# A change to a kernel

A Trainium2 kernel in Tile for eight cores. Each change is traced through the code before it is run; then its result is given, and at the end why.

## The inputs

From the reference program:

~~~python
D_MODEL = 1024
BATCH = 1
SEQ = 256
DEPTH = 1
DEC_BATCH = 1
DEC_SEQ = 1024
PAST_LEN = 128
N_GROUPS = 4
D_POOL = D_MODEL
D_CONV = D_MODEL
D_FNET = D_MODEL
G_POOL = D_POOL // N_GROUPS
G_FNET = D_FNET // N_GROUPS
POOL_WINDOWS = (2, 4, 8, 16)
CONV_WIDTH = 31
CONV_PAD = CONV_WIDTH // 2
D_FF = 4 * D_MODEL
D_PLE = 256
N_BRANCH = 3
D_IN = D_POOL + 2 * D_CONV + D_FNET + N_BRANCH * D_MODEL
SPLITS = (D_POOL, D_POOL + 2 * D_CONV, D_POOL + 2 * D_CONV + D_FNET)
EPS = 1e-6
kernel_name = "hybrid_pool_conv_fourier_encoder"
_first_inputs = setup_float32
_narrow_inputs = setup_float32
~~~

The reference program's inputs, by name, type and shape, before any split over the cores:

~~~text
x_prompt: bfloat16 [1, 256, 1024]
x_sample: bfloat16 [1, 1024, 1024]
p_prompt: bfloat16 [1, 1, 256, 256]
p_sample: bfloat16 [1, 1, 1024, 256]
norm_mix_g: bfloat16 [1, 1024]
w_in: bfloat16 [1, 1024, 7168]
b_gate: bfloat16 [1, 3072]
pool_w: bfloat16 [1, 4, 256, 256]
pool_scale: bfloat16 [1, 1024]
conv_w: bfloat16 [1, 31, 1024]
conv_b: bfloat16 [1, 1024]
conv_ln_g: bfloat16 [1, 1024]
conv_ln_b: bfloat16 [1, 1024]
conv_out_w: bfloat16 [1, 1024, 1024]
fnet_w: bfloat16 [1, 4, 256, 256]
w_o: bfloat16 [1, 1024, 1024]
norm_ff_g: bfloat16 [1, 1024]
w_ff1: bfloat16 [1, 1024, 4096]
w_ff2: bfloat16 [1, 4096, 1024]
norm_ple_g: bfloat16 [1, 1024]
w_ple_gate: bfloat16 [1, 1024, 1024]
w_ple_proj: bfloat16 [1, 256, 1024]
final_norm_g: bfloat16 [1024]
~~~

## The kernel

This version passes the check below.

~~~python
import numpy as np
import ml_dtypes
from concourse import mybir
import concourse.bass as bass
BF = mybir.dt.bfloat16
F32 = mybir.dt.float32
ACTF = mybir.ActivationFunctionType
ALU = mybir.AluOpType
A8 = ("core_a", "core_b", "hbm")
GROUPS = [list(range(8))]
EPS = 1e-6
NS, NP = 1024, 256
SPLITS = [(0, 112), (112, 160)]
def input_shard_spec():
    return {
        "p_prompt": (None, None, A8, None),
        "p_sample": (None, None, A8, None),
        "conv_w": (None, None, A8),
        "conv_b": (None, A8),
        "fnet_w": (None, ("core_a", "core_b"), None, None),
    }
def _tables():
    bf = ml_dtypes.bfloat16
    ident = np.zeros((128, 160), np.float32)
    ident[np.arange(128), np.arange(128)] = 1.0
    ident[np.arange(128), 128 + np.arange(128) % 32] = 1.0
    c = np.arange(256)
    ang = 2 * np.pi * ((c[:, None] * c[None, :]) % 256) / 256
    chan = np.stack([np.cos(ang), np.sin(ang)], axis=1) / 16.0
    def seq(n):
        half = n // 2
        t = np.arange(half)
        per = []
        for h in range(2):
            k = 2 * np.arange(half) + h
            a = 2 * np.pi * ((t[:, None] * k[None, :]) % n) / n
            per.append(np.stack([np.cos(a), -np.sin(a)], axis=1) / np.sqrt(n))
        return np.stack(per)
    core = np.zeros((8, 40), np.float32)
    for p in range(8):
        g, h = p // 2, p % 2
        w = 2 << g
        core[p, 0] = 1.0 / w
        core[p, 1] = 1.0 if h == 0 else -1.0
        t = np.arange(16)
        lo = np.maximum(t - w // 2, 0)
        core[p, 8:16] = (w / (t + w // 2 - 1 - lo + 1))[:8]
        e = np.arange(8)
        hi = np.minimum(e + w // 2 - 1, 7)
        core[p, 16:24] = w / (hi - (e - w // 2) + 1)
    return (ident.astype(bf), chan.astype(bf), seq(NS).astype(bf), seq(NP).astype(bf), core)
I32 = mybir.dt.int32
ET = mybir.EngineType
def kernel(tc, ins, outs):
    nc = tc.nc
    V, S, T, G = nc.vector, nc.scalar, nc.tensor, nc.gpsimd
    pid = nc.partition_id()
    grp, par = pid >> 1, pid & 1
    wh = nc.s_assert_within(1 << grp, 1, 8)
    t_id, t_chan, t_seq_s, t_seq_p, t_core = _tables()
    c_id = nc.inline_tensor(t_id, name="c_ident")
    c_chan = nc.inline_tensor(t_chan, name="c_chan")
    c_ss = nc.inline_tensor(t_seq_s, name="c_seqs")
    c_sp = nc.inline_tensor(t_seq_p, name="c_seqp")
    c_core = nc.inline_tensor(t_core, name="c_core")
    w_in = ins["w_in"][0]
    w_in_k = w_in.rearrange("(k p) n -> p k n", p=128)
    xs_d, xp_d = ins["x_sample"][0], ins["x_prompt"][0]
    SY = mybir.DependencyInfo(mybir.DependencyClass.Sync, mybir.DependencyReason.DATA)
    issued = []
    DEPTH = 3
    with (
        tc.manual_schedule(engines={ET.PE, ET.Activation, ET.DVE, ET.SP, ET.Pool}),
        tc.sbuf_pool(name="const", bufs=1) as cst,
        tc.sbuf_pool(name="wstream", bufs=8) as wst,
        tc.psum_pool(name="ps", bufs=6) as psp,
        tc.psum_pool(name="pst", bufs=2) as pst,
        tc.sbuf_pool(name="persist", bufs=1) as per,
    ):
        def load(out, src, throttle=True):
            i = nc.sync.dma_start(out=out, in_=src)
            if throttle:
                if len(issued) >= DEPTH:
                    tc.add_manual_dep(i.ins, issued[-DEPTH].ins.name, SY, reason="bounded prefetch")
                issued.append(i)
            return i
        idm = cst.tile([128, 160], BF, name="idm")
        ident = idm[:, 0:128]
        rowsA = cst.tile([40, 128], BF, name="rowsA")
        rowsB = cst.tile([64, 128], BF, name="rowsB")
        corec = cst.tile([128, 40], F32, name="corec")
        warm = cst.tile([128, 2], F32, name="warm")
        epsm = cst.tile([128, 4], F32, name="epsm")
        onesm = cst.tile([128, 128], BF, name="onesm")
        r8 = lambda name: ins[name][0].rearrange("(k p) -> k p", p=128)
        G.dma_start(out=idm[:], in_=c_id[:])
        S.dma_start(out=rowsA[0:8, :], in_=r8("norm_mix_g"))
        G.dma_start(out=rowsA[8:39, :], in_=ins["conv_w"][0])
        G.dma_start(out=rowsA[39:40, :], in_=ins["conv_b"][:])
        G.dma_start(out=corec[:], in_=c_core[bass.ds(pid, 1), :].broadcast_to([128, 40]))
        V.memset(warm[:], 0.0)
        S.activation(warm[:, 1:2], warm[:, 0:1], ACTF.Sigmoid)
        G.memset(epsm[:], -0.5)
        G.memset(onesm[:], 1.0 / 1024)
        chunks = {}
        def wload(key, src, pool=None, name="wchunk"):
            t = (pool or wst).tile([128, 8, 512], BF, name=name)
            for h in range(2):
                load(t[:, 4 * h:4 * h + 4, :], src[:, 4 * h:4 * h + 4, :])
            chunks[key] = t
        hT = per.tile([128, 8, 160], F32, name="hT")
        xg = per.tile([128, 8, 160], BF, name="xg")
        gates = per.tile([128, 24, 160], BF, name="gates")
        ppj = per.tile([128, 8, 160], BF, name="ppj")
        vA = per.tile([128, 40], F32, name="vA")
        vB = per.tile([128, 64], F32, name="vB")
        pT = per.tile([128, 2, 160], BF, name="pT")
        ppw = per.tile([128, 2, 1024], BF, name="ppw")
        plw = per.tile([128, 4, 2, 256], BF, name="plw")
        poolR = per.tile([128, 8, 160], BF, name="poolR")
        convR = per.tile([128, 8, 160], BF, name="convR")
        fR = per.tile([128, 8, 2, 80], BF, name="fR")
        vg = lambda k: vA[:, k:k + 1]
        vb = lambda i: vB[:, i:i + 1]
        kview = lambda name: ins[name][0].rearrange("(k p) n -> p k n", p=128)
        def gate_tiles(ms):
            for m3 in range(0, len(ms), 3):
                grp3 = ms[m3:m3 + 3]
                ps = psp.tile([128, 3, 160], F32, name="mm")
                for q, m in enumerate(grp3):
                    w = chunks[("g", m // 4)]
                    for k in range(8):
                        T.matmul(ps[:, q, :], lhsT=w[:, k, (m % 4) * 128:(m % 4) * 128 + 128], rhs=xg[:, k, :], start=(k == 0), stop=(k == 7))
                    S.activation(gates[:, m, :], ps[:, q, :], ACTF.Sigmoid, bias=vb(m))
        with tc.sbuf_pool(name="stage1", bufs=1) as s1:
            wfn = s1.tile([128, 8, 256], BF, name="wfn")
            wmix = s1.tile([128, 8, 3, 128], BF, name="wmix")
            xT = s1.tile([128, 8, 1280], BF, name="xT")
            xf = s1.tile([128, 8, 640], BF, name="xf")
            xq = [wst.tile([128, 4, 1024], BF, name="wchunk") for _ in range(3)]
            xt = [xq[i // 4][:, i % 4, :] for i in range(12)]
            fw = s1.tile([128, 2, 256], BF, name="fw")
            chm = s1.tile([128, 2, 2, 256], BF, name="chm")
            tsp = s1.tile([128, 2, 128], BF, name="tsp")
            tss = s1.tile([128, 4, 2, 512], BF, name="tss")
            po_s = s1.tile([128, 256], BF, name="po_s")
            po_p = s1.tile([32, 256], BF, name="po_p")
            poolS = s1.tile([128, 8, 160], BF, name="poolS")
            convS = s1.tile([128, 8, 160], BF, name="convS")
            fS = s1.tile([128, 8, 2, 80], BF, name="fS")
            def xload(i):
                src = xs_d[i * 128:(i + 1) * 128, :] if i < 8 else xp_d[(i - 8) * 128:(i - 7) * 128, :]
                load(xt[i], src, False)
            def mload(a):
                load(wmix[:, :, a, :], w_in_k[:, :, bass.ds((1024, 2048, 0)[a] + pid * 128, 128)], False)
            for i in range(4):
                xload(i)
            mload(1)
            mload(0)
            for i in range(4, 10):
                xload(i)
            mload(2)
            load(wfn[:], w_in_k[:, :, bass.ds(3072 + grp * 256, 256)])
            xo_s, xo_p = xt[10], xq[2][0:32, 3, :]
            load(xo_s, xs_d[bass.ds(pid * 128, 128), :])
            load(xo_p, xp_d[bass.ds(pid * 32, 32), :])
            for (r0, name, n) in ((0, "b_gate", 24), (24, "pool_scale", 8), (32, "conv_ln_g", 8), (40, "conv_ln_b", 8), (48, "norm_ff_g", 8), (56, "norm_ple_g", 8)):
                load(rowsB[r0:r0 + n, :], r8(name), False)
            load(fw[:], ins["fnet_w"][0, 0].rearrange("(k p) n -> p k n", p=128))
            load(chm[:], c_chan[:].rearrange("(k p) s n -> p k s n", p=128))
            load(po_s[:], ins["p_sample"][0, 0])
            load(po_p[:], ins["p_prompt"][0, 0])
            load(tss[:], c_ss[bass.ds(par, 1)][0].rearrange("(k p) s n -> p k s n", p=128))
            load(tsp[:], c_sp[bass.ds(par, 1)][0])
            for m in (4, 5, 0, 1, 2, 3):
                wload(("g", m), w_in_k[:, :, 4096 + m * 512:4096 + (m + 1) * 512])
            load(plw[:], ins["pool_w"][0].rearrange("g (k p) n -> p g k n", p=128))
            load(ppw[:], ins["w_ple_proj"][0].rearrange("(k p) n -> p k n", p=128))
            for m in range(2):
                wload(("co", m), kview("conv_out_w")[:, :, m * 512:(m + 1) * 512])
            for m in range(2):
                wload(("wo", m), kview("w_o")[:, :, m * 512:(m + 1) * 512])
            ss = s1.tile([128, 10], F32, name="ss")
            rs = s1.tile([128, 10], F32, name="rs")
            junk = s1.tile([128, 1024], BF, name="junk")
            sig = s1.tile([128, 1280], BF, name="sig")
            vpad = s1.tile([128, 1360], BF, name="vpad")
            upad = s1.tile([128, 1313], BF, name="upad")
            csum = s1.tile([128, 1313], F32, name="csum")
            mch = s1.tile([128, 2, 512], BF, name="mch")
            uf = s1.tile([128, 2, 640], BF, name="uf")
            vf = s1.tile([128, 5, 512], BF, name="vf")
            wp = s1.tile([128, 4, 8], BF, name="wp")
            dw = s1.tile([128, 32, 32], BF, name="dw")
            dd = s1.tile([128, 1280], F32, name="dd")
            RW = 1328
            rep = [s1.tile([128, RW], BF, name="rep%d" % r) for r in range(4)]
            def sq(i):
                S.activation(junk[:], xt[i], ACTF.Square, accum_out=ss[:, i:i + 1])
            def rsq(i, n):
                G.tensor_scalar(out=ss[:, i:i + n], in0=ss[:, i:i + n], scalar1=1.0 / 1024, scalar2=EPS, op0=ALU.mult, op1=ALU.add)
                G.tensor_tensor(out=rs[:, i:i + n], in0=ss[:, i:i + n], in1=epsm[:, 0:n], op=ALU.pow)
            def xmul(i):
                V.tensor_scalar(out=xt[i], in0=xt[i], scalar1=rs[:, i:i + 1], scalar2=None, op0=ALU.mult)
            tps = {}
            def xtr(i):
                tp = pst.tile([128, 8, 128], BF, name="tp")
                for k in range(8):
                    T.transpose(tp[:, k, :], xt[i][:, k * 128:(k + 1) * 128], ident)
                tps[i] = tp
            def xev(i):
                V.tensor_copy(xT[:, :, i * 128:(i + 1) * 128], tps.pop(i)[:])
            def mscale(a):
                for k in range(8):
                    G.tensor_scalar(out=wmix[:, k, a, :], in0=wmix[:, k, a, :], scalar1=vg(k), scalar2=None, op0=ALU.mult)
            def flip(i1, c0):
                S.activation(xf[:, :, c0:c0 + 128], xT[:, :, i1 * 128:(i1 + 1) * 128], ACTF.Copy, scale=corec[:, 1:2])
            def fold(i0, c0):
                G.tensor_tensor(out=xf[:, :, c0:c0 + 128], in0=xf[:, :, c0:c0 + 128], in1=xT[:, :, i0 * 128:(i0 + 1) * 128], op=ALU.add)
            def stage1(a, c0, n):
                ps = psp.tile([128, 512], F32, name="mm")
                for k in range(8):
                    T.matmul(ps[:, :n], lhsT=wmix[:, k, a, :], rhs=xT[:, k, c0:c0 + n], start=(k == 0), stop=(k == 7))
                return ps
            def fproj(c0, n):
                for cb in range(2):
                    ps = psp.tile([128, 512], F32, name="mm")
                    for k in range(8):
                        T.matmul(ps[:, :n], lhsT=wfn[:, k, cb * 128:(cb + 1) * 128], rhs=xf[:, k, c0:c0 + n], start=(k == 0), stop=(k == 7))
                    S.copy(uf[:, cb, c0:c0 + n], ps[:, :n])
            def repc(eng, r, j):
                d, s_ = rep[r][32 * j:32 * j + 32, :], vpad[32 * r:32 * r + 32, 8 * j:8 * j + RW]
                (S.copy if eng is S else eng.tensor_copy)(d, s_)
            vp = pst.tile([128, 128], BF, name="tp")
            T.transpose(vp[:, 0:40], rowsA[:], ident[:40, :40])
            V.tensor_copy(vA[:], vp[:, 0:40])
            V.memset(wp[:], 0.0)
            for r in range(4):
                for j in range(4):
                    nt = min(8, 31 - 8 * j)
                    V.tensor_copy(wp[32 * j:32 * j + 32, r, 0:nt], vA[32 * r:32 * r + 32, 8 + 8 * j:8 + 8 * j + nt])
            for (t, a, b) in ((vpad, 0, 15), (vpad, 1039, 1054), (vpad, 1310, 1360), (upad, 0, 9), (upad, 1033, 1049), (upad, 1305, 1313)):
                G.memset(t[:, a:b], 0.0)
            for i in range(10):
                sq(i)
            rsq(0, 2)
            mscale(1)
            rsq(2, 2)
            mscale(0)
            xmul(0)
            xtr(0)
            xmul(1)
            xtr(1)
            V.tensor_tensor(out=dw[:], in0=wp[:].rearrange("p r i -> p (r i)").unsqueeze(2).broadcast_to([128, 32, 32]),
                            in1=idm[:, 128:160].unsqueeze(1).broadcast_to([128, 32, 32]), op=ALU.mult)
            xev(0)
            xmul(2)
            xtr(2)
            xev(1)
            xmul(3)
            xtr(3)
            xev(2)
            rsq(4, 2)
            rsq(6, 2)
            xmul(4)
            xev(3)
            pg0 = stage1(1, 0, 512)
            xmul(5)
            xtr(4)
            xev(4)
            xtr(5)
            pa0 = stage1(0, 0, 512)
            xmul(6)
            xev(5)
            xtr(6)
            xmul(7)
            xev(6)
            xtr(7)
            xev(7)
            S.activation(sig[:, 0:512], pg0[:], ACTF.Sigmoid)
            V.tensor_tensor(out=vpad[:, 15:527], in0=pa0[:], in1=sig[:, 0:512], op=ALU.mult)
            rsq(8, 2)
            xmul(8)
            xmul(9)
            pg1 = stage1(1, 512, 512)
            xtr(8)
            xtr(9)
            xev(8)
            xev(9)
            pa1 = stage1(0, 512, 512)
            S.activation(sig[:, 512:1024], pg1[:], ACTF.Sigmoid)
            for i in range(4):
                flip(i + 4, 128 * i)
                fold(i, 128 * i)
                if i == 0:
                    mscale(2)
            for k in range(8):
                G.tensor_scalar(out=wfn[:, k, :], in0=wfn[:, k, :], scalar1=vg(k), scalar2=None, op0=ALU.mult)
            flip(9, 512)
            fold(8, 512)
            pg2 = stage1(1, 1024, 256)
            S.activation(sig[:, 1024:1280], pg2[:, :256], ACTF.Sigmoid)
            pa2 = stage1(0, 1024, 256)
            V.tensor_tensor(out=vpad[:, 527:1039], in0=pa1[:], in1=sig[:, 512:1024], op=ALU.mult)
            V.tensor_tensor(out=vpad[:, 1054:1310], in0=pa2[:, :256], in1=sig[:, 1024:1280], op=ALU.mult)
            for (d0, n, c0) in ((0, 128, pid * 128), (128, 32, pid * 32 + 1024)):
                G.tensor_tensor(out=xg[:, :, d0:d0 + n], in0=xT[:, :, bass.ds(c0, n)], in1=vA[:, 0:8].unsqueeze(2).broadcast_to([128, 8, n]), op=ALU.mult)
            pu0 = stage1(2, 0, 512)
            S.copy(upad[:, 9:521], pu0[:])
            repc(S, 3, 3)
            pu1 = stage1(2, 512, 512)
            S.copy(upad[:, 521:1033], pu1[:])
            pu2 = stage1(2, 1024, 256)
            S.copy(upad[:, 1049:1305], pu2[:, :256])
            repc(S, 2, 3)
            for r in range(4):
                for j in range(4):
                    if (r, j) not in ((3, 3), (2, 3)):
                        repc(V, r, j)
            for cb in range(2):
                pm = psp.tile([128, 512], F32, name="mm")
                for s in range(2):
                    for kb in range(2):
                        T.matmul(pm[:, s * 256:(s + 1) * 256], lhsT=chm[:, kb, s, cb * 128:(cb + 1) * 128], rhs=fw[:, kb, :],
                                 start=(kb == 0), stop=(kb == 1))
                S.copy(mch[:, cb, :], pm[:])
            fproj(0, 512)
            fproj(512, 128)
            V.tensor_tensor_scan(out=csum[:], data0=upad[:], data1=upad[:], initial=0.0, op0=ALU.add, op1=ALU.bypass)
            for (c0, n, base) in ((0, 1024, 9), (1024, 256, 1049)):
                V.tensor_tensor(out=dd[:, c0:c0 + n], in0=csum[:, bass.ds(wh + (base - 1), n)],
                                in1=csum[:, bass.ds((base - 1) - wh, n)], op=ALU.subtract)
                V.tensor_tensor(out=dd[:, c0:c0 + 8], in0=dd[:, c0:c0 + 8], in1=corec[:, 8:16], op=ALU.mult)
                V.tensor_tensor(out=dd[:, c0 + n - 8:c0 + n], in0=dd[:, c0 + n - 8:c0 + n], in1=corec[:, 16:24], op=ALU.mult)
                td = n // 8
                o0 = 0 if c0 == 0 else 128
                V.scalar_tensor_tensor(out=poolS[:, :, o0:o0 + td], in0=dd[:, c0:c0 + n].rearrange("p (j t) -> p j t", t=td),
                                       scalar=corec[:, 0:1], in1=upad[:, base:base + n].rearrange("p (j t) -> p j t", t=td),
                                       op0=ALU.mult, op1=ALU.subtract)
            with tc.collective(replica_groups=GROUPS, shared_outs=[poolR[:], convR[:], fR[:]], sems=3) as cc:
                def send(i, dst, src):
                    return cc.remote_dma_broadcast_einops(dst, src, remote_sem=cc.sems[i], rearrange="R p S f -> S p R f")
                i0 = send(0, poolR[:], poolS[:])
                for (b0, n) in ((0, 512), (512, 512), (1039, 256)):
                    ps = psp.tile([128, 512], F32, name="mm")
                    for i in range(8):
                        for r in range(4):
                            T.matmul(ps[32 * r:32 * r + 32, :n], lhsT=dw[:, r * 8 + i, :], rhs=rep[r][:, b0 + i:b0 + i + n],
                                     start=(i == 0), stop=(i == 7), tile_position=(0, 32 * r))
                    if n == 512:
                        j0 = b0 // 128
                        S.activation(convS[:, j0:j0 + 4, 0:128], ps[:].rearrange("p (j t) -> p j t", t=128), ACTF.Identity, bias=vA[:, 39:40])
                    else:
                        S.activation(convS[:, :, 128:160], ps[:, :256].rearrange("p (j t) -> p j t", t=32), ACTF.Identity, bias=vA[:, 39:40])
                i1 = send(1, convR[:], convS[:])
                for tb in range(5):
                    ps = psp.tile([128, 512], F32, name="mm")
                    for cb in range(2):
                        T.matmul(ps[:], lhsT=uf[:, cb, tb * 128:(tb + 1) * 128], rhs=mch[:, cb, :], start=(cb == 0), stop=(cb == 1))
                    if tb % 2 == 0:
                        V.tensor_copy(vf[:, tb, :], ps[:])
                    else:
                        S.copy(vf[:, tb, :], ps[:])
                tp = pst.tile([128, 8, 128], BF, name="tp")
                for k in range(8):
                    T.transpose(tp[:, k, :], xo_s[:, k * 128:(k + 1) * 128], ident)
                S.copy(hT[:, :, 0:128], tp[:])
                tp = pst.tile([128, 8, 128], BF, name="tp")
                for k in range(8):
                    T.transpose(tp[:, k, :32], xo_p[:, k * 128:(k + 1) * 128], ident[:32, :32])
                S.copy(hT[:, :, 128:160], tp[:, :, :32])
                for cb in range(2):
                    ps = psp.tile([128, 512], F32, name="mm")
                    for tb in range(4):
                        for s in range(2):
                            T.matmul(ps[:], lhsT=vf[:, tb, s * 256 + cb * 128:s * 256 + cb * 128 + 128], rhs=tss[:, tb, s, :],
                                     start=(tb == 0 and s == 0), stop=(tb == 3 and s == 1))
                    V.tensor_copy(fS[:, :, cb, 0:64], ps[:].rearrange("p (j t) -> p j t", t=64))
                    pq = psp.tile([128, 512], F32, name="mm")
                    for s in range(2):
                        T.matmul(pq[:, :128], lhsT=vf[:, 4, s * 256 + cb * 128:s * 256 + cb * 128 + 128], rhs=tsp[:, s, :],
                                 start=(s == 0), stop=(s == 1))
                    S.copy(fS[:, :, cb, 64:80], pq[:, :128].rearrange("p (j t) -> p j t", t=16))
                fl = "p r c t -> p r (c t)"
                i2 = send(2, fR[:].rearrange(fl), fS[:].rearrange(fl))
                cc.wait_inc(cc.sems[1], i1, acquire=[convR[:]])
                cc.wait_inc(cc.sems[0], i0, acquire=[poolR[:]])
                cc.wait_inc(cc.sems[2], i2, acquire=[fR[:]])
            vp = pst.tile([128, 128], BF, name="tp")
            T.transpose(vp[:, 0:64], rowsB[:], ident[:64, :64])
            S.copy(vB[:], vp[:, 0:64])
            tp = pst.tile([128, 8, 128], BF, name="tp")
            for k in range(2):
                T.transpose(tp[:, k, :], po_s[:, k * 128:(k + 1) * 128], ident)
                T.transpose(tp[:, 2 + k, :32], po_p[:, k * 128:(k + 1) * 128], ident[:32, :32])
            S.copy(pT[:, :, 0:128], tp[:, 0:2, :])
            S.copy(pT[:, :, 128:160], tp[:, 2:4, :32])
            gate_tiles(list(range(16, 24)))
        GM = ((0, 3), (3, 3), (6, 2))
        def rsqrt(pool, x, src, n, tag):
            V.tensor_scalar(out=x, in0=src, scalar1=EPS, scalar2=None, op0=ALU.add)
            y = pool.tile([128, n], F32, name="rq_y" + tag)
            u = pool.tile([128, n], F32, name="rq_u" + tag)
            V.tensor_scalar(out=y[:].bitcast(I32), in0=x.bitcast(I32), scalar1=1, scalar2=None, op0=ALU.logical_shift_right)
            V.tensor_scalar(out=y[:].bitcast(I32), in0=y[:].bitcast(I32), scalar1=-1.0, scalar2=float(0x5F3759DF), op0=ALU.mult, op1=ALU.add)
            for it in range(3):
                V.scalar_tensor_tensor(out=u[:], in0=y[:], scalar=-0.5, in1=y[:], op0=ALU.mult, op1=ALU.mult)
                V.tensor_tensor(out=u[:], in0=u[:], in1=x, op=ALU.mult)
                V.scalar_tensor_tensor(out=x if it == 2 else y[:], in0=u[:], scalar=1.5, in1=y[:], op0=ALU.add, op1=ALU.mult)
        def bc(ap, n, m):
            return ap.unsqueeze(1).broadcast_to([128, m, n])
        with tc.sbuf_pool(name="stage2", bufs=1, reuse_waits="tile") as sb:
          hg = sb.tile([128, 8, 160], BF, name="hg")
          hid = sb.tile([128, 32, 160], BF, name="hid")
          gfin = sb.tile([128, 1024], BF, name="gfin")
          with tc.sbuf_pool(name="stage2a", bufs=1, reuse_waits="tile") as s2:
            for m in range(8):
                wload(("f1", m), kview("w_ff1")[:, :, m * 512:(m + 1) * 512])
            w2v = ins["w_ff2"][0].rearrange("(g k p) n -> g p k n", p=128, k=8)
            for half in range(2):
                for kg in range(4):
                    wload(("f2", half, kg), w2v[kg][:, :, half * 512:(half + 1) * 512])
                if half == 0:
                    for m in range(2):
                        wload(("pg", m), kview("w_ple_gate")[:, :, m * 512:(m + 1) * 512], sb, "pg%d" % m)
                    load(gfin[:], ins["final_norm_g"][:].unsqueeze(0).broadcast_to([128, 1024]))
            xc = s2.tile([128, 8, 160], BF, name="xc")
            mean = s2.tile([128, 160], F32, name="mean")
            sq1 = s2.tile([128, 8, 160], BF, name="sq1")
            sl = s2.tile([128, 8, 160], BF, name="sl")
            rstd = s2.tile([128, 160], F32, name="rstd")
            t0 = s2.tile([128, 8, 160], BF, name="t0")
            t1 = s2.tile([128, 8, 160], BF, name="t1")
            t2 = s2.tile([128, 8, 160], BF, name="t2")
            mrg = s2.tile([128, 8, 160], BF, name="mrg")
            sq2 = s2.tile([128, 8, 160], BF, name="sq2")
            pm = psp.tile([128, 160], F32, name="mm")
            for k in range(8):
                T.matmul(pm[:], lhsT=onesm[:], rhs=convR[:, k, :], start=(k == 0), stop=(k == 7))
            V.tensor_copy(mean[:], pm[:])
            V.tensor_tensor(out=xc[:], in0=convR[:], in1=bc(mean[:], 160, 8), op=ALU.subtract)
            V.tensor_tensor(out=sq1[:], in0=xc[:], in1=xc[:], op=ALU.mult)
            gate_tiles(list(range(0, 6)))
            pv = psp.tile([128, 160], F32, name="mm")
            for k in range(8):
                T.matmul(pv[:], lhsT=onesm[:], rhs=sq1[:, k, :], start=(k == 0), stop=(k == 7))
            rsqrt(s2, rstd[:], pv[:], 160, "a")
            V.tensor_tensor(out=xc[:], in0=xc[:], in1=bc(rstd[:], 160, 8), op=ALU.mult)
            for cb in range(2):
                for h in range(2):
                    fr = fR[:].rearrange("p (g h) c t -> p h c g t", h=2)[:, h, cb]
                    gg = gates[:, 16:24, :].rearrange("p (g c) t -> p c g t", c=2)[:, cb]
                    oo = t1[:].rearrange("p (g c) t -> p c g t", c=2)[:, cb]
                    for (a, b, u, v) in ((0, 128, 0, 64), (128, 160, 64, 80)):
                        G.tensor_tensor(out=oo[:, :, a:b].rearrange("p g (t h) -> p h g t", h=2)[:, h],
                                        in0=gg[:, :, a:b].rearrange("p g (t h) -> p h g t", h=2)[:, h], in1=fr[:, :, u:v], op=ALU.mult)
            gate_tiles(list(range(6, 12)))
            for k in range(8):
                S.activation(sl[:, k, :], xc[:, k, :], ACTF.Sigmoid, bias=vb(40 + k), scale=vb(32 + k))
                V.tensor_scalar(out=xc[:, k, :], in0=xc[:, k, :], scalar1=vb(32 + k), scalar2=vb(40 + k), op0=ALU.mult, op1=ALU.add)
            gate_tiles(list(range(12, 16)))
            for h in range(2):
                V.tensor_tensor(out=sl[:, 4 * h:4 * h + 4, :], in0=sl[:, 4 * h:4 * h + 4, :], in1=xc[:, 4 * h:4 * h + 4, :], op=ALU.mult)
            for (m0, nm) in GM:
                ps = psp.tile([128, 3, 160], F32, name="mm")
                for q in range(nm):
                    m = m0 + q
                    for cb in range(2):
                        T.matmul(ps[:, q, :], lhsT=plw[:, m // 2, cb, (m % 2) * 128:(m % 2) * 128 + 128], rhs=poolR[:, (m // 2) * 2 + cb, :],
                                 start=(cb == 0), stop=(cb == 1))
                    V.scalar_tensor_tensor(out=t0[:, m, :], in0=ps[:, q, :], scalar=vb(24 + m), in1=gates[:, m, :], op0=ALU.mult, op1=ALU.mult)
            V.tensor_tensor(out=t0[:], in0=t0[:], in1=t1[:], op=ALU.add)
            def dense(groups, key, rhs, evac):
                m0, nm = groups[0]
                pss = [psp.tile([128, 3, 160], F32, name="mm") for _ in range(nm)]
                def mm(ps, q, m, k):
                    w = chunks[(key, m // 4)]
                    T.matmul(ps[:, q, :], lhsT=w[:, k, (m % 4) * 128:(m % 4) * 128 + 128], rhs=rhs[:, k, :], start=(k == 0), stop=(k == 7))
                for k in range(8):
                    for q in range(nm):
                        mm(pss[q], 0, m0 + q, k)
                for q in range(nm):
                    evac(m0 + q, 1, pss[q])
                for (m0, nm) in groups[1:]:
                    ps = psp.tile([128, 3, 160], F32, name="mm")
                    for q in range(nm):
                        for k in range(8):
                            mm(ps, q, m0 + q, k)
                    evac(m0, nm, ps)
            def ev_co(m0, nm, ps):
                V.tensor_tensor(out=t2[:, m0:m0 + nm, :], in0=ps[:, 0:nm, :], in1=gates[:, 8 + m0:8 + m0 + nm, :], op=ALU.mult)
                V.tensor_tensor(out=mrg[:, m0:m0 + nm, :], in0=t2[:, m0:m0 + nm, :], in1=t0[:, m0:m0 + nm, :], op=ALU.add)
            dense(GM, "co", sl, ev_co)
            for (m0, nm) in GM:
                ps = psp.tile([128, 3, 160], F32, name="mm")
                for q in range(nm):
                    for k in range(2):
                        T.matmul(ps[:, q, :], lhsT=ppw[:, k, (m0 + q) * 128:(m0 + q + 1) * 128], rhs=pT[:, k, :], start=(k == 0), stop=(k == 1))
                S.copy(ppj[:, m0:m0 + nm, :], ps[:, 0:nm, :])
            def ev_wo(m0, nm, ps):
                V.tensor_tensor(out=hT[:, m0:m0 + nm, :], in0=ps[:, 0:nm, :], in1=hT[:, m0:m0 + nm, :], op=ALU.add)
                for m in range(m0, m0 + nm):
                    V.tensor_scalar(out=hg[:, m, :], in0=hT[:, m, :], scalar1=vb(48 + m), scalar2=None, op0=ALU.mult)
                S.activation(sq2[:, m0:m0 + nm, :], hT[:, m0:m0 + nm, :], ACTF.Square)
            dense(GM, "wo", mrg, ev_wo)
            pr = pst.tile([128, 160], F32, name="tp")
            r2 = sb.tile([128, 160], F32, name="r2")
            def ev_f1(m0, nm, ps):
                rl = sb.tile([128, 3, 160], BF, name="rl%d" % (m0 % 2))
                S.activation(rl[:, 0:nm, :], ps[:, 0:nm, :], ACTF.Relu)
                V.tensor_tensor(out=hid[:, m0:m0 + nm, :], in0=rl[:, 0:nm, :], in1=rl[:, 0:nm, :], op=ALU.mult)
                if m0 == 0:
                    for m in range(8):
                        T.matmul(pr[:], lhsT=onesm[:], rhs=sq2[:, m, :], start=(m == 0), stop=(m == 7))
                    V.tensor_scalar(out=r2[:], in0=pr[:], scalar1=EPS, scalar2=None, op0=ALU.add)
                    V.reciprocal(r2[:], r2[:])
            dense([(m0, min(3, 32 - m0)) for m0 in range(0, 32, 3)], "f1", hg, ev_f1)
          with tc.sbuf_pool(name="stage2b", bufs=1, reuse_waits="tile") as s3:
            st_ = {}
            for si, (c0, c1) in enumerate(SPLITS):
                n = c1 - c0
                d = dict(n=n, c0=c0, c1=c1)
                for nm_, dt_ in (("hg3", BF), ("sq3", BF), ("tmp", F32), ("h3", BF), ("sq4", BF), ("pg", F32)):
                    d[nm_] = s3.tile([128, 8, n], dt_, name="%s_%d" % (nm_, si))
                d["r3"] = s3.tile([128, n], F32, name="r3_%d" % si)
                d["rf"] = s3.tile([128, 1], F32, name="rf_%d" % si)
                d["ob"] = s3.tile([n, 1024], BF, name="ob_%d" % si)
                d["oa"] = s3.tile([n, 8, 1024], BF, name="oa_%d" % si)
                st_[si] = d
            def ff2(si, half):
                d = st_[si]
                n, c0, c1 = d["n"], d["c0"], d["c1"]
                ps = psp.tile([128, 4, n], F32, name="mm")
                for q in range(4):
                    for k in range(32):
                        w = chunks[("f2", half, k // 8)]
                        T.matmul(ps[:, q, :], lhsT=w[:, k % 8, q * 128:(q + 1) * 128], rhs=hid[:, k, c0:c1], start=(k == 0), stop=(k == 31))
                ms = slice(half * 4, half * 4 + 4)
                V.tensor_tensor(out=d["tmp"][:, ms, :], in0=ps[:], in1=bc(r2[:, c0:c1], n, 4), op=ALU.mult)
                V.tensor_tensor(out=hT[:, ms, c0:c1], in0=d["tmp"][:, ms, :], in1=hT[:, ms, c0:c1], op=ALU.add)
                S.activation(d["sq3"][:, ms, :], hT[:, ms, c0:c1], ACTF.Square)
                for m in range(half * 4, half * 4 + 4):
                    V.tensor_scalar(out=d["hg3"][:, m, :], in0=hT[:, m, c0:c1], scalar1=vb(56 + m), scalar2=None, op0=ALU.mult)
            def norm3(si):
                d = st_[si]
                pr = psp.tile([128, d["n"]], F32, name="mm")
                for m in range(8):
                    T.matmul(pr[:], lhsT=onesm[:], rhs=d["sq3"][:, m, :], start=(m == 0), stop=(m == 7))
                rsqrt(s3, d["r3"][:], pr[:], d["n"], "b%d" % si)
            def ple(si, half):
                d = st_[si]
                n, c0, c1 = d["n"], d["c0"], d["c1"]
                ms = slice(half * 4, half * 4 + 4)
                ps = psp.tile([128, 4, n], F32, name="mm")
                w = chunks[("pg", half)]
                for q in range(4):
                    for k in range(8):
                        T.matmul(ps[:, q, :], lhsT=w[:, k, q * 128:(q + 1) * 128], rhs=d["hg3"][:, k, :], start=(k == 0), stop=(k == 7))
                pg = d["pg"]
                V.tensor_tensor(out=pg[:, ms, :], in0=ps[:], in1=bc(d["r3"][:], n, 4), op=ALU.mult)
                S.activation(pg[:, ms, :], pg[:, ms, :], ACTF.Sigmoid)
            def ple2(si, half):
                d = st_[si]
                n, c0, c1 = d["n"], d["c0"], d["c1"]
                ms = slice(half * 4, half * 4 + 4)
                pg = d["pg"]
                V.tensor_tensor(out=pg[:, ms, :], in0=pg[:, ms, :], in1=ppj[:, ms, c0:c1], op=ALU.mult)
                V.tensor_tensor(out=d["h3"][:, ms, :], in0=pg[:, ms, :], in1=hT[:, ms, c0:c1], op=ALU.add)
                S.activation(d["sq4"][:, ms, :], d["h3"][:, ms, :], ACTF.Square)
            def fin(si):
                d = st_[si]
                n, c0, c1 = d["n"], d["c0"], d["c1"]
                st = psp.tile([128, 1], F32, name="mm")
                otp = pst.tile([128, 8, 128], BF, name="tp")
                for m in range(8):
                    T.transpose(otp[:n, m, :], d["h3"][:, m, :], ident)
                for m in range(8):
                    T.matmul(st[:n, :], lhsT=d["sq4"][:, m, :], rhs=onesm[:, 0:1], start=(m == 0), stop=(m == 7))
                rf, ob, oa = d["rf"], d["ob"], d["oa"]
                V.tensor_scalar(out=rf[:n, :], in0=st[:n, :], scalar1=EPS, scalar2=None, op0=ALU.add)
                G.tensor_tensor(out=rf[:n, :], in0=rf[:n, :], in1=epsm[:n, 0:1], op=ALU.pow)
                V.scalar_tensor_tensor(out=ob[:], in0=otp[:n].rearrange("p k f -> p (k f)"), scalar=rf[:n, :], in1=gfin[:n, :], op0=ALU.mult, op1=ALU.mult)
                with tc.collective(replica_groups=GROUPS, shared_outs=[oa[:]], sems=1) as cc:
                    inc = cc.remote_dma_broadcast_einops(oa[:], ob[:], remote_sem=cc.sems[0], repeat="R p f -> S p R f")
                    cc.wait_inc(cc.sems[0], inc, acquire=[oa[:]])
                osv = outs[1][0].rearrange("(r q) d -> q r d", q=128)
                opv = outs[0][0].rearrange("(r q) d -> q r d", q=32)
                se = min(c1, 128)
                if c0 < se:
                    nc.sync.dma_start(out=osv[c0:se], in_=oa[0:se - c0])
                if c1 > 128:
                    b = max(c0, 128)
                    nc.scalar.dma_start(out=opv[b - 128:c1 - 128], in_=oa[b - c0:n])
            ff2(0, 0)
            ff2(0, 1)
            ff2(1, 0)
            norm3(0)
            ple(0, 0)
            ple(0, 1)
            ple2(0, 0)
            ple2(0, 1)
            ff2(1, 1)
            fin(0)
            norm3(1)
            ple(1, 0)
            ple2(1, 0)
            ple(1, 1)
            ple2(1, 1)
            fin(1)
~~~

## The check

Each version is built for the chip and then run in the instruction-level simulator with its race detector on. The run must end, and the outputs must be finite and agree with the reference within bounds. A version can fail by a data race, a semaphore race, a deadlock, NaN or inf, wrong values, a read of memory that it has not written, or a refusal by the build. The simulator fills memory that was never written with NaN and refuses most reads of bytes that still belong to an earlier tile. Tile gives a tile its slot at its first write; tiles of one tag take their slots in the order in which the code first writes them, while other ready work may be reordered; a deadlock over slots is found when the kernel is built.

## Change 1, to the kernel above

~~~diff
--- before.py
+++ after.py
@@ -68,7 +68,7 @@
     xs_d, xp_d = ins["x_sample"][0], ins["x_prompt"][0]
     SY = mybir.DependencyInfo(mybir.DependencyClass.Sync, mybir.DependencyReason.DATA)
     issued = []
-    DEPTH = 3
+    DEPTH = 4
     with (
         tc.manual_schedule(engines={ET.PE, ET.Activation, ET.DVE, ET.SP, ET.Pool}),
         tc.sbuf_pool(name="const", bufs=1) as cst,
@@ -77,7 +77,7 @@
         tc.psum_pool(name="pst", bufs=2) as pst,
         tc.sbuf_pool(name="persist", bufs=1) as per,
     ):
-        def load(out, src, throttle=True):
+        def load(out, src, throttle=False):
             i = nc.sync.dma_start(out=out, in_=src)
             if throttle:
                 if len(issued) >= DEPTH:
@@ -106,7 +106,7 @@
         def wload(key, src, pool=None, name="wchunk"):
             t = (pool or wst).tile([128, 8, 512], BF, name=name)
             for h in range(2):
-                load(t[:, 4 * h:4 * h + 4, :], src[:, 4 * h:4 * h + 4, :])
+                load(t[:, 4 * h:4 * h + 4, :], src[:, 4 * h:4 * h + 4, :], True)
             chunks[key] = t
         hT = per.tile([128, 8, 160], F32, name="hT")
         xg = per.tile([128, 8, 160], BF, name="xg")
@@ -131,6 +131,7 @@
                     w = chunks[("g", m // 4)]
                     for k in range(8):
                         T.matmul(ps[:, q, :], lhsT=w[:, k, (m % 4) * 128:(m % 4) * 128 + 128], rhs=xg[:, k, :], start=(k == 0), stop=(k == 7))
+                for q, m in enumerate(grp3):
                     S.activation(gates[:, m, :], ps[:, q, :], ACTF.Sigmoid, bias=vb(m))
         with tc.sbuf_pool(name="stage1", bufs=1) as s1:
             wfn = s1.tile([128, 8, 256], BF, name="wfn")
@@ -209,10 +210,10 @@
                     T.transpose(tp[:, k, :], xt[i][:, k * 128:(k + 1) * 128], ident)
                 tps[i] = tp
             def xev(i):
-                V.tensor_copy(xT[:, :, i * 128:(i + 1) * 128], tps.pop(i)[:])
+                (S.copy if i in (6, 8, 9) else V.tensor_copy)(xT[:, :, i * 128:(i + 1) * 128], tps.pop(i)[:])
             def mscale(a):
                 for k in range(8):
-                    G.tensor_scalar(out=wmix[:, k, a, :], in0=wmix[:, k, a, :], scalar1=vg(k), scalar2=None, op0=ALU.mult)
+                    V.tensor_scalar(out=wmix[:, k, a, :], in0=wmix[:, k, a, :], scalar1=vg(k), scalar2=None, op0=ALU.mult)
             def flip(i1, c0):
                 S.activation(xf[:, :, c0:c0 + 128], xT[:, :, i1 * 128:(i1 + 1) * 128], ACTF.Copy, scale=corec[:, 1:2])
             def fold(i0, c0):
@@ -241,43 +242,48 @@
                     V.tensor_copy(wp[32 * j:32 * j + 32, r, 0:nt], vA[32 * r:32 * r + 32, 8 + 8 * j:8 + 8 * j + nt])
             for (t, a, b) in ((vpad, 0, 15), (vpad, 1039, 1054), (vpad, 1310, 1360), (upad, 0, 9), (upad, 1033, 1049), (upad, 1305, 1313)):
                 G.memset(t[:, a:b], 0.0)
-            for i in range(10):
+            for i in range(7):
                 sq(i)
-            rsq(0, 2)
-            mscale(1)
-            rsq(2, 2)
-            mscale(0)
+            rsq(0, 1)
+            rsq(1, 1)
+            rsq(2, 1)
+            rsq(3, 1)
             xmul(0)
             xtr(0)
             xmul(1)
             xtr(1)
-            V.tensor_tensor(out=dw[:], in0=wp[:].rearrange("p r i -> p (r i)").unsqueeze(2).broadcast_to([128, 32, 32]),
-                            in1=idm[:, 128:160].unsqueeze(1).broadcast_to([128, 32, 32]), op=ALU.mult)
             xev(0)
             xmul(2)
             xtr(2)
             xev(1)
+            mscale(1)
             xmul(3)
             xtr(3)
             xev(2)
-            rsq(4, 2)
-            rsq(6, 2)
+            xev(3)
+            mscale(0)
+            rsq(4, 1)
+            rsq(5, 1)
+            rsq(6, 1)
+            rsq(7, 1)
+            pg0 = stage1(1, 0, 512)
             xmul(4)
-            xev(3)
-            pg0 = stage1(1, 0, 512)
+            xtr(4)
             xmul(5)
-            xtr(4)
+            xtr(5)
             xev(4)
-            xtr(5)
+            xev(5)
             pa0 = stage1(0, 0, 512)
             xmul(6)
-            xev(5)
             xtr(6)
+            sq(7)
+            S.activation(sig[:, 0:512], pg0[:], ACTF.Sigmoid)
+            xev(6)
+            sq(8)
+            sq(9)
             xmul(7)
-            xev(6)
             xtr(7)
             xev(7)
-            S.activation(sig[:, 0:512], pg0[:], ACTF.Sigmoid)
             V.tensor_tensor(out=vpad[:, 15:527], in0=pa0[:], in1=sig[:, 0:512], op=ALU.mult)
             rsq(8, 2)
             xmul(8)
@@ -288,18 +294,17 @@
             xev(8)
             xev(9)
             pa1 = stage1(0, 512, 512)
+            mscale(2)
             S.activation(sig[:, 512:1024], pg1[:], ACTF.Sigmoid)
             for i in range(4):
                 flip(i + 4, 128 * i)
                 fold(i, 128 * i)
-                if i == 0:
-                    mscale(2)
             for k in range(8):
-                G.tensor_scalar(out=wfn[:, k, :], in0=wfn[:, k, :], scalar1=vg(k), scalar2=None, op0=ALU.mult)
+                V.tensor_scalar(out=wfn[:, k, :], in0=wfn[:, k, :], scalar1=vg(k), scalar2=None, op0=ALU.mult)
+            pg2 = stage1(1, 1024, 256)
+            S.activation(sig[:, 1024:1280], pg2[:, :256], ACTF.Sigmoid)
             flip(9, 512)
             fold(8, 512)
-            pg2 = stage1(1, 1024, 256)
-            S.activation(sig[:, 1024:1280], pg2[:, :256], ACTF.Sigmoid)
             pa2 = stage1(0, 1024, 256)
             V.tensor_tensor(out=vpad[:, 527:1039], in0=pa1[:], in1=sig[:, 512:1024], op=ALU.mult)
             V.tensor_tensor(out=vpad[:, 1054:1310], in0=pa2[:, :256], in1=sig[:, 1024:1280], op=ALU.mult)
@@ -317,6 +322,8 @@
                 for j in range(4):
                     if (r, j) not in ((3, 3), (2, 3)):
                         repc(V, r, j)
+            V.tensor_tensor(out=dw[:], in0=wp[:].rearrange("p r i -> p (r i)").unsqueeze(2).broadcast_to([128, 32, 32]),
+                            in1=idm[:, 128:160].unsqueeze(1).broadcast_to([128, 32, 32]), op=ALU.mult)
             for cb in range(2):
                 pm = psp.tile([128, 512], F32, name="mm")
                 for s in range(2):
@@ -468,6 +475,8 @@
                     for cb in range(2):
                         T.matmul(ps[:, q, :], lhsT=plw[:, m // 2, cb, (m % 2) * 128:(m % 2) * 128 + 128], rhs=poolR[:, (m // 2) * 2 + cb, :],
                                  start=(cb == 0), stop=(cb == 1))
+                for q in range(nm):
+                    m = m0 + q
                     V.scalar_tensor_tensor(out=t0[:, m, :], in0=ps[:, q, :], scalar=vb(24 + m), in1=gates[:, m, :], op0=ALU.mult, op1=ALU.mult)
             V.tensor_tensor(out=t0[:], in0=t0[:], in1=t1[:], op=ALU.add)
             def dense(groups, key, rhs, evac):
~~~

### Trace

Step 1. Hunks in order.
- `DEPTH = 4`: one more bounded load in flight on the SP queue.
- `throttle=False` as default, with `True` passed only in `wload`: `wfn`, `xo_s`, `xo_p`, `fw`, `chm`, `po_s`, `po_p`, `tss`, `tsp`, `plw`, `ppw`, `gfin` lose the manual dependency.
- `gate_tiles`: sigmoids move after all matmuls of a group; tag `mm`, `gates`.
- `xev`: tiles 6, 8, 9 evacuate on ScalarE; tag `tp`, `xT`.
- `mscale`: from GpSimd to VectorE; `wmix`.
- Large hunk: `sq` loop cut to 7, `rsq` mostly split into single columns, `sq(7)`, `sq(8)`, `sq(9)` placed later, `xtr`/`xev`/`mscale`/`stage1` reordered, `dw` removed here; `ss`, `rs`, `junk`, `xt`.
- `mscale(2)` moves ahead; `wfn` scaling goes to VectorE; `pg2` and its sigmoid precede `flip(9, 512)`.
- `dw` is built after the `repc` loop.
- Pool branch: the `t0` products follow the matmuls of all `q`.

Step 2. Throttling. Does a load lose an ordering that correctness needed? The removed edge is labelled `bounded prefetch` and names an earlier load of unrelated bytes. Each consumer reads the destination tile itself, and Tile generates the waits from tile accesses. For `wload`, `issued` now counts only chunk halves: the fifth half depends on `issued[-4]`, the first, which sits earlier on the same queue. An edge to an earlier load cannot form a cycle.

Step 3. Tag `wchunk`, 8 slots. First writes: `xq[0]`, `xq[1]`, `xq[2]`, then `("g",4)`, `("g",5)`, `("g",0)`, `("g",1)`, `("g",2)`, making 8. `("g",3)` waits for `xq[0]`, whose last reader is `xtr(3)`. `xtr(3)` depends on x tiles, `c_ident` and the statistics, all loaded ahead of that point. The slot wait can be met, and `rowsB`, `fw` and `tss` are issued before it.

Step 4. `gate_tiles`. For q = 0, 1, 2 three groups write columns 0–159, 160–319, 320–479 of one bank: 3·160·4 = 1920 bytes. Does `start` at q = 1 damage q = 0? The Trainium skill's PSUM page states that `first_mm` clears the bits of the bank and not its data; group 0 has already had its k = 7 matmul, so its sums remain. The later sigmoids read complete values, and PE no longer writes the bank between reads. The `t0` loop has the same shape, with `m = m0 + q` restored in the second loop, so the indices agree.

Step 5. `ss` and `rs`, by hand. Writers of `ss` are
`S.activation(junk[:], xt[i], ACTF.Square, accum_out=ss[:, i:i + 1])`
and the first line of `rsq`, `G.tensor_scalar(out=ss[:, i:i + n], in0=ss[:, i:i + n], ...)`. No memset touches `ss`; the memsets cover `warm`, `epsm`, `onesm`, `wp`, and parts of `vpad` and `upad`.
First trip: `for i in range(7): sq(i)` writes columns 0 to 6. `rsq(0, 1)` reads column 0, which is written; `rsq(3, 1)` reads column 3, written.
Second batch: `rsq(4, 1)` reads column 4, `rsq(5, 1)` column 5, `rsq(6, 1)` column 6, all written. `rsq(7, 1)` reads `ss[:, 7:8]`. Who wrote column 7? The loop ended at i = 6. `sq(7)` stands below `pg0`, `xtr(4)`, `xtr(5)`, `pa0` and `xtr(6)`, after `rsq(7, 1)` in code order.

Step 6. Could Tile put `sq(7)` ahead of that read? Dependencies are recorded as instructions are traced. When `rsq(7, 1)` is traced, column 7 has no producer; `sq(7)` is traced later as a writer of a column already read, so it must follow GpSimd's read and in-place write. Both engines are also in `tc.manual_schedule(...)`. The order is therefore read, then first real write, on every schedule that honours the recorded dependencies.
The `ss` tile itself has its slot from `sq(0)`, so the access is inside a live tile but on bytes never written. `stage1` is opened while all earlier pools are still open, and no pool has been closed, so no earlier tile's data lies there; the simulator's fill is NaN.

Step 7. Consequence. Unless that read is refused first, `rsq(7, 1)` computes NaN·(1/1024)+EPS into `ss[:, 7:8]`, then `pow` into `rs[:, 7:8]`. `sq(7)` afterwards puts the sum of squares in `ss[:, 7:8]`, but nothing recomputes `rs[:, 7:8]`: the next call is `rsq(8, 2)`, covering columns 8 and 9. `xmul(7)` multiplies `xt[7]` by `rs[:, 7:8]`, `xtr(7)` and `xev(7)` carry that into `xT[:, :, 896:1024]`, and `flip(7, 384)`, `stage1(1, 512, 512)` and `xg` on core 7 consume it. The stale value would not be masked anywhere.

Step 8. Columns 8 and 9: `sq(8)` and `sq(9)` precede `rsq(8, 2)` in code and also precede `xmul(8)` and `xmul(9)`, so they square unscaled x. `sq(7)` likewise precedes `xmul(7)`. The defect is confined to column 7.

Step 9. Tag `tp`, 2 slots, in the new order: `vp` is evacuated at once to `vA`; then tr0, tr1, ev0, tr2, ev1, tr3, ev2, ev3, tr4, tr5, ev4, ev5, tr6, ev6, tr7, ev7, tr8, tr9, ev8, ev9. At most two are live. `xev(6)` on ScalarE waits for `xtr(6)`; ahead of it on ScalarE stand `sq(7)` and the sigmoid of `pg0`, which need only `xt[7]` and earlier matmuls. No cycle forms. A ScalarE copy from bf16 PSUM into bf16 SBUF is a permitted read and write.

Step 10. Tag `mm`, 6 slots: `pg0`, `pa0`, `pg1`, `pa1`, `pg2`, `pa2`. `pu0` takes the slot of `pg0`, freed by the first sigmoid; `pu1` follows the `vpad[:, 15:527]` product that releases `pa0`; `pu2` follows the second sigmoid. All releases stand earlier in code. `pg0` reads `xT` columns 0–511, written by ev0 to ev3, and `wmix` branch 1, scaled by `mscale(1)` before it. `pa0` follows `mscale(0)`, and `pu0` follows `mscale(2)`.

Step 11. Remaining moves. VectorE's scaling takes `vg(k)`, an fp32 [128,1] pointer scalar, with bf16 SBUF data, which is legal, and `vA` is filled before the first use. `dw` is now written after `repc`; `wp` has no later writer, and the first reader of `dw` is the convolution inside the collective. `epsm[:, 0:1]` is written by `G.memset(epsm[:], -0.5)`. These moves close.

Step 12. Weighing. One fault stands: `rsq(7, 1)` reads `ss[:, 7:8]` before `sq(7)`, the only producer of that column. It is certain on every schedule and comes early. The first thing met should be the read of unwritten memory by GpSimd; a report naming NaN is the nearest alternative. The forecast is failure by that read.

Verdict before the run: it reads memory that it has not written, or goes out of bounds (chance of passing: 3 in 100).

### Result

The version read memory that it had not written, or went out of bounds.

~~~text
concourse.bass_interp.WorkerFailure: Worker process crashed during simulation: 1 (exit code 1), 2 (exit code 1), 3 (exit code 1), 4 (exit code 1), 5 (exit code 1), 6 (exit code 1), 7 (exit code 1), 8 (exit code 1)
Worker 1 raised RuntimeError: Attempt to read data for sbuf tensor ss_240 (id: 51) accessed memory that's uninitialized
(The other workers' errors are in this exception's `raised`, and on stderr.)
~~~

## Trying a fix

Step 5 found this fault. The tensor `ss_240` of the message is the tile `ss`; the unwritten bytes are `ss[:, 7:8]`, which `rsq(7, 1)` reads although `sq(7)` stands later. The repair moves only `rsq(7, 1)` to just after `sq(7)` and keeps the change's later place for that square.

~~~diff
--- before.py
+++ after.py
@@ -266,5 +266,4 @@
             rsq(5, 1)
             rsq(6, 1)
-            rsq(7, 1)
             pg0 = stage1(1, 0, 512)
             xmul(4)
@@ -278,4 +277,5 @@
             xtr(6)
             sq(7)
+            rsq(7, 1)
             S.activation(sig[:, 0:512], pg0[:], ACTF.Sigmoid)
             xev(6)
~~~

`sq(7)` now writes the column before GpSimd reads it, and `xmul(7)` still follows with `rs[:, 7:8]` filled. Columns 0 to 6, 8 and 9 already have their squares first. The moved call needs only `sq(7)` and `epsm`, so GpSimd's order closes no cycle. The two `tp` slots and six `mm` slots keep their order. A remaining risk is a second fault in the reordering that the early stop hid; the trace's slot counts speak against it. Chance of passing: 92 in 100.

The patched version passed the check.

The pass confirms that moving the one call is enough in the simulator; the patched version was not run on a chip. It cures the fault and adds no order beyond what the data needs. It gives up only the early place of `rsq(7, 1)`. Extending the loop to `range(8)` would also mend it, but would give up the later place of `sq(7)`. The change's other hunks passed only together.

## Why change 1 failed

The check refuses this read of unwritten memory, and no recorded dependency can supply a producer that is traced after its reader. In the kernel before the change, `for i in range(10)` traced every square before the first `rsq`, which protected the column.

A chip would be harmed too (not run): `rs[:, 7:8]` would come from leftover bytes, nothing recomputes it, and `xmul(7)` spreads it.

The trace in hindsight. Step 5 decided it by running the loop to its last trip, i = 6, and asking who wrote column 7; step 6 fixed the order with `sq(7)` traced after the read.

Step 9 is false where it says that `sq(7)` and the sigmoid "need only `xt[7]` and earlier matmuls": `sq(7)` also writes `ss[:, 7:8]`, so in the failing version it must follow `rsq(7, 1)`, as step 6 itself states. That adds no cycle, because `rsq(7, 1)` waits for no `tp` tile. Step 1 is false for `wfn`, `xo_s` and `xo_p`: they were the first three throttled loads, and with `DEPTH = 3` the test `len(issued) >= DEPTH` gave them no manual dependency to lose.

The recounted figures hold: 1920 bytes in a bank, 8 `wchunk` slots before `("g",3)`, at most two `tp` tiles live, columns 896 to 1023 of `xT`. The run showed no second fault. The pass of the patched version settles, for the simulator, the doubts over throttling, slots and moved engines.

To carry over. When a loop that fills columns of a statistics tile is shortened and its last trips are moved later, match every later read of a column to the trip that writes it and check that the write comes first in the code. A reader traced before its writer gets no wait; the writer is made to follow it instead.
